# A change to a kernel

A Trainium2 kernel in Tile. Each change is traced through the code before it is run; then its result is given, and at the end why.

## The inputs

From the reference program:

~~~python
D_MODEL = 1024
BATCH = 1
SEQ = 512
DEPTH = 4
N_MIXERS = 3
CHUNK = 64
NORM_EPS = 1e-6
RET_HEADS = 4
RET_QK_DIM = D_MODEL // RET_HEADS
RET_V_DIM = 2 * D_MODEL // RET_HEADS
RET_IN = 2 * RET_HEADS * RET_QK_DIM + 2 * RET_HEADS * RET_V_DIM
ROPE_BASE = 10000.0
CONV_WIDTH = 31
GLA_HEADS = 4
GLA_K_DIM = D_MODEL // 2 // GLA_HEADS
GLA_V_DIM = D_MODEL // GLA_HEADS
GLA_IN = 2 * GLA_HEADS * GLA_K_DIM + 2 * GLA_HEADS * GLA_V_DIM
GLA_GATE_RANK = 16
GLA_GATE_NORMALIZER = 16.0
D_FF = 4 * D_MODEL
N_RET = (DEPTH + 2) // 3
N_CONV = (DEPTH + 1) // 3
N_GLA = DEPTH // 3
F32 = jnp.float32
kernel_name = "hybrid_retention_conformer_gla_encoder"
~~~

The reference program's inputs, by name, type and shape:

~~~text
x: float32 [1, 512, 1024]
positions: int32 [1, 512]
norm_gains: float32 [4, 4, 1024]
ret_w_in: float32 [2, 1024, 6144]
ret_decay_logit: float32 [2, 2, 4]
ret_w_out: float32 [2, 2048, 1024]
conv_w_in: float32 [1, 1024, 2048]
conv_b_in: float32 [1, 2048]
conv_w_dw: float32 [1, 31, 1024]
conv_b_dw: float32 [1, 1024]
conv_ln_gain: float32 [1, 1024]
conv_ln_bias: float32 [1, 1024]
conv_w_out: float32 [1, 1024, 1024]
conv_b_out: float32 [1, 1024]
gla_w_in: float32 [1, 1024, 3072]
gla_gate_w1: float32 [1, 2, 1024, 16]
gla_gate_w2: float32 [1, 2, 16, 512]
gla_gate_b: float32 [1, 2, 512]
gla_norm_gain: float32 [1, 256]
gla_w_out: float32 [1, 1024, 1024]
mlp_w_up: float32 [4, 1024, 4096]
mlp_w_down: float32 [4, 4096, 1024]
~~~

## The kernel

This version passes the check below. Parts that the changes do not touch are left out, as marked.

~~~python
from contextlib import ExitStack
import numpy as np
import concourse.bass as bass
import concourse.tile as tile
from concourse import mybir
from concourse._compat import with_exitstack
F32 = mybir.dt.float32
F32R = mybir.dt.float32r
I32 = mybir.dt.int32
U8 = mybir.dt.uint8
AF = mybir.ActivationFunctionType
# ... lines 12 to 17 stand in the diff
D = 1024
KD = D // P
DEPTH = 4
EPS = 1e-6
HEADS = 4
CW = 31
PAD = CW // 2
TP = T + 2 * PAD
HALVES = ((0, T // 2), (T // 2, T))
# ... lines 27 to 33 left out
_cols("gain", DEPTH * 4 * KD)
# ... lines 35 to 40 left out
_cols("gla_gate_b", 2 * HEADS)
_cols("gla_norm_gain", 2)
_cols("decay", 2 * 2 * HEADS)
_cols("inv_freq", 1)
INV_2PI = "0.15915494309189533576888376337251436203445964574046"
def _pieces(n):
    from fractions import Fraction
    rest = Fraction(INV_2PI)
    out = []
    for _ in range(n):
        e = 0
        while rest * Fraction(2) ** e < 2048:
            e += 1
        top = int(rest * Fraction(2) ** e)
        out.append(float(Fraction(top) / Fraction(2) ** e))
        rest -= Fraction(top) / Fraction(2) ** e
    return out
TURN = _pieces(5)
MAGIC = 12582912.0
# ... lines 60 to 73 stand in the diff
        K = self.K
        nc = K.nc
        i = self.loaded
# ... lines 77 to 87 stand in the diff
        while len(self.ready) < 1 + ahead and self.loaded < self.n:
# ... lines 89 to 106 stand in the diff
        self.acc = K.rp.tile([P, T], F32, name="acc", tag="acc", bufs=2)
        self.seen = {}
    def add(self, src, c, square=True, scale=1.0):
        K = self.K
        nc = K.nc
        a, b = c
        first = [h for h in HALVES if a <= h[0] and h[1] <= b and not self.seen.get(h)]
        if square:
            if first:
                nc.scalar.activation(self.acc[:, a:b], src, AF.Square, scale=scale)
            else:
                t = K.tmp()
                nc.scalar.activation(t[:, a:b], src, AF.Square, scale=scale)
                nc.vector.tensor_tensor(self.acc[:, a:b], self.acc[:, a:b], t[:, a:b], ALU.add)
        else:
            if first:
                nc.scalar.activation(self.acc[:, a:b], src, AF.Copy)
            else:
                nc.vector.tensor_tensor(self.acc[:, a:b], self.acc[:, a:b], src, ALU.add)
# ... lines 126 to 128 left out
    def mean(self, c):
        K = self.K
        a, b = c
        ps = K.st()
        K.nc.tensor.matmul(ps[:, a:b], lhsT=self.ones, rhs=self.acc[:, a:b], start=True, stop=True)
        return ps
class Close:
    def __init__(self, K, layer, which, nxt):
        self.K, self.layer, self.which, self.nxt = K, layer, which, nxt
# ... lines 138 to 143 left out
    def first(self, n, ps):
        self.K.nc.scalar.activation(self.y(n), ps, AF.Copy)
    def add(self, n, ps, c=(0, T)):
# ... lines 147 to 153 left out
    def half(self, c):
        K, nc = self.K, self.K.nc
        a, b = c
        if self.r is None:
            self.r = K.rp.tile([P, T], F32, name="ro", tag="ro", bufs=1)
            if self.nxt is not None:
                K.X = K.new_x()
        K.rsqrt(self.r, self.sum.mean(c), c)
        ts = {}
        with K.tc.manual_schedule(engines={DVE}):
            for k in range(KD + 2):
                if k < KD:
                    ts[k] = K.tmp()
                    nc.vector.scalar_tensor_tensor(ts[k][:, a:b], self.ys[k][:, a:b], K.gain(self.layer, self.which, k), self.r[:, a:b], ALU.mult, ALU.mult)
                if 1 <= k <= KD:
                    hk = K.h[k - 1][:, a:b]
                    nc.vector.tensor_tensor(hk, hk, ts[k - 1][:, a:b], ALU.add)
                    if self.nxt is None:
                        nc.sync.dma_start(K.out[(k - 1) * P:k * P, a:b], hk)
                    else:
                        K.split_hi(K.X[k - 1], hk, c, K.gain(*self.nxt, k - 1))
                if k >= 2 and self.nxt is not None:
                    K.split_lo(K.X[k - 2], K.h[k - 2][:, a:b], c, K.gain(*self.nxt, k - 2))
class Kern:
    def __init__(self, ctx, tc, xT, pos, cst, wst, out):
# ... lines 179 to 181 left out
        self.wbufs = 6
        pool = lambda n, **k: ctx.enter_context(tc.tile_pool(name=n, bufs=1, **k))
        self.cp = pool("cp")
        self.wp = pool("wp")
        self.hp = pool("hp")
        self.tp = pool("tp")
        self.rp = pool("rp")
        self.pp = pool("pp", space=PSUM)
# ... lines 190 to 201 stand in the diff
        def const(name, v, w=P):
            t = self.cp.tile([P, w], F32, name=name)
            nc.vector.memset(t, v)
            return t
        self.ones = {n: const(f"ones{n}", 1.0 / n) for n in (D, 512)}
        self.eps = const("eps", EPS, 1)
        self.onecol = const("onecol", 1.0 / P, 1)
    def after(self, us, fn):
        self.later.append([us, fn])
    def tick(self, us):
        for e in self.later:
            e[0] -= us
        while self.later and self.later[0][0] <= 0:
            self.later.pop(0)[1]()
    def flush(self):
        while self.later:
            self.later.pop(0)[1]()
    def col(self, name, i=0):
        c = _COLS[name] + i
        return self.cst[:, c:c + 1]
    def gain(self, layer, which, i):
        return self.col("gain", (layer * 4 + which) * KD + i)
    def tmp(self):
        return self.tp.tile([P, T], F32, name="tmp", tag="tmp", bufs=6)
    def ps(self):
        return self.pp.tile([P, T], F32, name="ps", tag="ps", bufs=7)
    def st(self):
        return self.pp.tile([P, T], F32, name="st", tag="st", bufs=1)
    def pair(self, pool, tag, bufs, w=T):
        hi = pool.tile([P, w], F32R, name=f"{tag}h", tag=tag, bufs=bufs)
        lo = pool.tile([P, w], F32R, name=f"{tag}l", tag=tag, bufs=bufs)
        return hi, lo
    def split_hi(self, pr, src, c=(0, T), scale=None):
        hi = pr[0][:, c[0]:c[1]]
        if scale is None:
            self.nc.scalar.activation(hi, src, AF.Copy)
        else:
            self.nc.scalar.activation(hi, src, AF.Identity, scale=scale)
    def split_lo(self, pr, src, c=(0, T), scale=None):
        hi, lo = pr[0][:, c[0]:c[1]].bitcast(F32), pr[1][:, c[0]:c[1]]
        if scale is None:
            self.nc.vector.tensor_tensor(lo, src, hi, ALU.subtract)
        else:
            self.nc.vector.scalar_tensor_tensor(lo, src, scale, hi, ALU.mult, ALU.subtract)
    def split(self, pr, src, c=(0, T), scale=None):
        self.split_hi(pr, src, c, scale)
        self.split_lo(pr, src, c, scale)
# ... lines 249 to 254 left out
    def rsqrt(self, out, ms, c=(0, T), seed=None):
        nc = self.nc
        a, b = c
        y = self.tmp()
        z = self.tmp()
        nc.scalar.activation(y[:, a:b], ms[:, a:b], AF.Abs_reciprocal_sqrt, bias=self.eps)
        nc.vector.scalar_tensor_tensor(z[:, a:b], ms[:, a:b], self.eps, y[:, a:b], ALU.add, ALU.mult)
        nc.vector.scalar_tensor_tensor(z[:, a:b], z[:, a:b], -0.5, y[:, a:b], ALU.mult, ALU.mult)
        nc.vector.scalar_tensor_tensor(out[:, a:b], z[:, a:b], 1.5, y[:, a:b], ALU.add, ALU.mult)
    def cut(self, X, c):
        return X[0][:, c[0]:c[1]], X[1][:, c[0]:c[1]]
    def new_x(self):
        return [self.pair(self.hp, "x", 2 * KD) for _ in range(KD)]
# ... lines 268 to 274 stand in the diff
        s = Sums(self, self.ones[D])
        self.r = self.rp.tile([P, T], F32, name="rx", tag="rx", bufs=1)
        for k in range(KD):
            s.add(self.h[k], (0, T))
        def finish():
            self.rsqrt(self.r, s.mean((0, T)))
            then()
        self.after(us, finish)
    def lead(self, n, evac, then=None):
        pan = self.W.group(n)
        pss = [self.ps() for _ in range(n)]
        for c in HALVES:
            for k in range(KD):
                for i in range(n):
                    self.mm3(pss[i][:, c[0]:c[1]], pan[i].blk(k), self.cut(self.X[k], c), k == 0, k == KD - 1)
            self.flush()
        self.W.fill(self.wbufs - n)
        def rest():
            if then is not None:
                then()
            for i in range(n):
                evac(i, pss[i], (0, T))
        self.norm(1.5, rest)
    def proj(self, X=None, ks=KD):
        X = self.X if X is None else X
        p = self.W.next()
        ps = self.ps()
        for k in range(ks):
            self.mm3(ps, p.blk(k), X[k], k == 0, k == ks - 1)
        return ps
    def trail(self, tiles, evac, close):
        for c in HALVES:
            for blocks, X, n in tiles:
                ps = self.ps()
                for k in range(len(X)):
# ... lines 310 to 321 stand in the diff
                    lo, hi = c
                    t = self.tmp()
                    nc.vector.scalar_tensor_tensor(t[:, lo:hi], ps[:, lo:hi], 0.0, self.r[:, lo:hi], ALU.max, ALU.mult)
                    nc.scalar.activation(t[:, lo:hi], t[:, lo:hi], AF.Square)
                    self.split(act[n], t[:, lo:hi], c)
                n0 = 0
                if b == 0:
                    n0 = 4
                    self.lead(n0, up)
                for n in range(n0, KD):
                    up(n, self.proj(), (0, T))
                def down(n, ps, c):
                    if b == 0:
                        close.first(n, ps)
                    else:
                        close.add(n, ps, c)
                n1 = KD - 4 if b == FB - 1 else KD
                for n in range(n1):
                    down(n, self.proj(act), (0, T))
                    if b == FB - 1:
                        close.done(n)
                if n1 < KD:
                    pan = self.W.group(4, 4)
                    self.trail([([pan[i].blk(k) for k in range(KD)], act, n1 + i) for i in range(4)], down, close)
# ... lines 346 to 389 left out
    def retention(self, layer, j, close):
        nc = self.nc
        with self.tc.tile_pool(name="ret", bufs=1) as rp:
# ... lines 393 to 409 left out
            dist = rp.tile([P, EW], F32, name="dist")
            disti = rp.tile([P, EW], I32, name="disti", tag="E", bufs=1)
            nc.gpsimd.iota(disti, pattern=[[1, EW]], base=-384, channel_multiplier=-1)
            nc.gpsimd.tensor_copy(dist, disti)
            rcol = rp.tile([P, HEADS], F32, name="rcol")
            def tokens():
                st = self.st()
                for t in range(T // P):
                    nc.tensor.matmul(st[:, t:t + 1], lhsT=self.r[:, t * P:(t + 1) * P], rhs=self.onecol, start=True, stop=True)
                nc.vector.tensor_copy(rcol, st[:, :HEADS])
            def turn():
                if layer == 0:
                    self.angles(rp, "po", 8, cr, sr)
                nc.vector.tensor_tensor(cr, cr, self.r, ALU.mult)
                nc.vector.tensor_tensor(sr, sr, self.r, ALU.mult)
            def values(h):
                pan = self.W.group(4)
                v = []
                pss = [self.ps() for _ in range(4)]
                for half in ((0, 1), (2, 3)):
                    for k in range(KD):
                        wb = pan[k // 2].blk(k % 2, T)
                        for t in half:
                            self.mm3(pss[t], self.cut(self.X[k], (t * P, (t + 1) * P)), wb, k == 0, k == KD - 1)
                    if h == 0:
                        self.flush()
                def rest():
                    for t in range(4):
                        v.append(self.pair(rp, "v", 8))
# ... lines 439 to 445 stand in the diff
            def rotated():
                out = []
                for _ in range(2):
                    pa, pb = self.proj(), self.proj()
                    for p1, p2, op in ((pa, pb, ALU.subtract), (pb, pa, ALU.add)):
                        t1, t2 = self.tmp(), self.tmp()
# ... lines 452 to 454 left out
                        o = self.pair(rp, "qk", 8)
                        self.split(o, t1)
                        out.append(o)
                return out[:2], out[2:]
            def gates():
                g = []
                for f in range(4):
                    ps = self.proj()
                    g.append(rp.tile([P, T], F32, name="o", tag="o", bufs=4))
                    nc.vector.tensor_tensor(g[f], ps, self.r, ALU.mult)
                    nc.scalar.activation(g[f], g[f], AF.Silu)
                return g
            def gated(o):
                og = []
                for f in range(4):
                    ps = self.proj()
                    t = self.tmp()
                    nc.vector.tensor_tensor(t, ps, self.r, ALU.mult)
                    nc.scalar.activation(t, t, AF.Silu)
                    nc.vector.tensor_tensor(o[f], o[f], t, ALU.mult)
                    og.append(self.pair(rp, "po", 8))
                    self.split(og[f], o[f])
                return og
            def decay(h):
                E = rp.tile([P, EW], F32, name="E", tag="E", bufs=1)
# ... lines 480 to 483 left out
            def scores(q, k, E):
                ps4 = []
                for s in range(4):
                    ps = self.ps()
                    for i in range(2):
                        self.mm3(ps, self.cut(k[i], (s * P, (s + 1) * P)), q[i], i == 0, i == 1)
                    ps4.append(ps)
                pr = []
                for s in range(4):
                    t = self.tmp()
                    o = 384 - s * P
                    nc.vector.scalar_tensor_tensor(t, ps4[s], 1.0 / 16.0, E[:, o:o + T], ALU.mult, ALU.mult)
                    p = self.pair(rp, "po", 8)
                    self.split(p, t)
                    pr.append(p)
                return pr
            def attend(v, pr, g=None):
# ... lines 501 to 506 left out
                for f in range(4):
                    s2.add(pss[f], (0, T))
                    if g is None:
                        o.append(rp.tile([P, T], F32, name="o", tag="o", bufs=4))
                        nc.scalar.activation(o[f], pss[f], AF.Copy)
                    else:
                        o.append(g[f])
                        nc.vector.tensor_tensor(o[f], pss[f], g[f], ALU.mult)
                og = []
                def finish():
                    ro = self.rp.tile([P, T], F32, name="ro", tag="ro", bufs=1)
                    self.rsqrt(ro, s2.mean((0, T)))
                    for f in range(4):
                        nc.vector.tensor_tensor(o[f], o[f], ro, ALU.mult)
                        if g is not None:
                            og.append(self.pair(rp, "po", 8))
                            self.split(og[f], o[f])
                self.after(3.0, finish)
                return o if g is None else og
            def project(h, og):
                for m in range(4):
                    p = self.W.next()
                    for i in range(2):
                        ps = self.ps()
                        for k in range(4):
                            self.mm3(ps, p.blk(4 * i + k), og[k], k == 0, k == 3)
                        if h == 0:
                            close.first(2 * m + i, ps)
# ... lines 535 to 540 stand in the diff
                q, k = rotated()
                if h == 0:
                    g = gates()
                else:
# ... lines 545 to 557 stand in the diff
                msum = Sums(self, self.ones[D])
                ident = cp.tile([P, P], F32, name="ident")
                nc.gpsimd.memset(ident, 1.0)
                nc.gpsimd.affine_select(ident, ident, pattern=[[-1, P]], compare_op=ALU.is_equal, fill=0.0, base=0, channel_multiplier=1)
                def inp(n, ps, c):
                    i, gate = n // 2, n % 2 == 0
                    lo, hi = c
                    t = self.tmp()
                    nc.vector.tensor_tensor(t[:, lo:hi], ps[:, lo:hi], self.r[:, lo:hi], ALU.mult)
                    if gate:
                        if i not in sg:
                            sg[i] = cp.tile([P, T], F32, name="sg", tag="sg", bufs=2)
                        nc.scalar.activation(sg[i][:, lo:hi], t[:, lo:hi], AF.Sigmoid, bias=self.col("conv_b_in", KD + i))
                    else:
# ... lines 572 to 575 left out
                        nc.vector.scalar_tensor_tensor(hc[i][:, PAD + lo:PAD + hi], t[:, lo:hi], self.col("conv_b_in", i), sg[i][:, lo:hi], ALU.add, ALU.mult)
                whi = cp.tile([P, KD * CW], F32R, name="wdh")
                wlo = cp.tile([P, KD * CW], F32, name="wdl")
                wall = self.cst[:, _COLS["conv_w_dw"]:_COLS["conv_w_dw"] + KD * CW]
                nc.vector.tensor_copy(whi, wall)
                nc.vector.tensor_tensor(wlo, wall, whi.bitcast(F32), ALU.subtract)
# ... lines 582 to 590 left out
                def diag_taps(i):
                    npe, _ = self.taps[i]
# ... lines 593 to 605 left out
                        o = co[i] if n == 0 else cp.tile([P, T], F32, name="pr", tag="pr", bufs=3)
# ... lines 607 to 666 left out
            with self.tc.tile_pool(name="outp", bufs=1) as zp:
# ... lines 668 to 670 left out
                for c in HALVES:
                    lo, hi = c
                    mean = msum.mean(c)
                    nc.scalar.activation(mu[:, lo:hi], mean[:, lo:hi], AF.Copy)
                    nc.scalar.activation(var[:, lo:hi], mean[:, lo:hi], AF.Square)
                    sq = vsum.mean(c)
                    nc.vector.tensor_tensor(var[:, lo:hi], sq[:, lo:hi], var[:, lo:hi], ALU.subtract)
                    self.rsqrt(rs, var, c)
                    for i in range(KD):
                        z = co[i][:, lo:hi]
                        nc.vector.tensor_tensor(z, z, mu[:, lo:hi], ALU.subtract)
                        nc.vector.tensor_tensor(z, z, rs[:, lo:hi], ALU.mult)
                        nc.scalar.activation(z, z, AF.Silu, scale=self.col("conv_ln_gain", i), bias=self.col("conv_ln_bias", i))
                        self.split(Z[i], z, c)
                def outp(n, ps, c):
                    lo, hi = c
                    nc.vector.tensor_scalar(close.y(n)[:, lo:hi], ps[:, lo:hi], self.col("conv_b_out", n), None, ALU.add)
                pan = self.W.group(4)
                pss = [self.ps() for _ in range(4)]
                for c in HALVES:
                    for k in range(KD):
                        for i in range(4):
                            self.mm3(pss[i][:, c[0]:c[1]], pan[i].blk(k), self.cut(Z[k], c), k == 0, k == KD - 1)
                for i in range(4):
                    outp(i, pss[i], (0, T))
                    close.done(i)
                pan = self.W.group(4, 4)
                self.trail([([pan[i].blk(k) for k in range(KD)], Z, 4 + i) for i in range(4)], outp, close)
    def gla(self, layer, close):
        nc = self.nc
        NB = T // P
        G16 = 1.0 / 16.0
        with self.tc.tile_pool(name="gla", bufs=1) as gp:
            reset = gp.tile([P, 6 * P], F32, name="reset", tag="qs", bufs=2)[:, :T]
            nc.gpsimd.memset(reset, 1.0)
            nc.gpsimd.memset(reset.rearrange("p (b t) -> p b t", t=P)[:, :, 0:1], 0.0)
            diff = gp.tile([P, P], I32, name="diff", tag="qd", bufs=2)
            nc.gpsimd.iota(diff, pattern=[[-1, P]], base=0, channel_multiplier=1)
            later = gp.tile([P, P], U8, name="later")
            nc.gpsimd.tensor_scalar(later, diff, 0, None, ALU.is_gt)
            rcol = gp.tile([P, NB], F32, name="rcol")
            def tokens():
                st = self.st()
                for t in range(NB):
                    nc.tensor.matmul(st[:, t:t + 1], lhsT=self.r[:, t * P:(t + 1) * P], rhs=self.onecol, start=True, stop=True)
                nc.vector.tensor_copy(rcol, st[:, :NB])
            u1 = self.pair(gp, "og", 8)
            q, k = [None] * HEADS, [None] * HEADS
            def plain(dst, ps, c, scale, tag, bufs):
                lo, hi = c
                if dst[0][dst[1]] is None:
                    dst[0][dst[1]] = gp.tile([P, T], F32, name=tag, tag=tag, bufs=bufs)
                t = dst[0][dst[1]]
                if scale is None:
                    nc.vector.tensor_tensor(t[:, lo:hi], ps[:, lo:hi], self.r[:, lo:hi], ALU.mult)
                else:
                    nc.vector.scalar_tensor_tensor(t[:, lo:hi], ps[:, lo:hi], scale, self.r[:, lo:hi], ALU.mult, ALU.mult)
                return t
            SC = float(P) ** -0.5
            def first(i, ps, c):
                if i == 0:
                    t = self.tmp()
                    nc.vector.tensor_tensor(t[:, c[0]:c[1]], ps[:, c[0]:c[1]], self.r[:, c[0]:c[1]], ALU.mult)
                    self.split(u1, t[:, c[0]:c[1]], c)
                elif i == 1:
                    plain((q, 0), ps, c, SC, "q", 1)
# ... lines 737 to 761 stand in the diff
                out = {}
                for d in range(2):
                    c, tot = cum[h, d]
                    D = gp.tile([P, NB + 1], F32, name="D", tag="D", bufs=2)
                    nc.scalar.activation(D[:, :NB], tot, AF.Exp, scale=G16)
                    nc.vector.tensor_tensor(D[:, NB:], D[:, 1:2], D[:, 2:3], ALU.mult)
                    mid = gp.tile([P, NB], F32, name="mid", tag="mid", bufs=2)
                    nc.vector.tensor_copy(mid, c[:, P // 2 - 1::P])
                    df = self.tmp()
                    nc.vector.tensor_tensor(blocks(df), blocks(c), mid.unsqueeze(2).to_broadcast([P, NB, P]), ALU.subtract)
                    e1, e2 = self.tmp(), self.tmp()
                    sgn = 1.0 if d == 0 else -1.0
                    nc.scalar.activation(e1, df, AF.Exp, scale=sgn * G16)
                    nc.scalar.activation(e2, df, AF.Exp, scale=-sgn * G16)
                    qd = gp.tile([P, T], F32, name="qd", tag="qd", bufs=2)
                    kd = gp.tile([P, T], F32, name="kd", tag="kd", bufs=2)
                    nc.vector.tensor_tensor(qd, q[h], e1, ALU.mult)
                    nc.vector.tensor_tensor(kd, k[h], e2, ALU.mult)
                    far, near = self.tmp(), self.tmp()
                    nc.vector.tensor_tensor(blocks(far[:, :3 * P]), tot[:, :3].unsqueeze(2).to_broadcast([P, 3, P]), blocks(c[:, :3 * P]), ALU.subtract)
                    nc.scalar.activation(far[:, :3 * P], far[:, :3 * P], AF.Exp, scale=G16)
                    nc.scalar.activation(near[:, :3 * P], c[:, P:], AF.Exp, scale=G16)
                    ks = gp.tile([P, 3 * P], F32, name="ks", tag="ks", bufs=2)
                    qs = gp.tile([P, 6 * P], F32, name="qs", tag="qs", bufs=2)
                    mul = lambda o, a, b: nc.vector.tensor_tensor(o, a, b, ALU.mult)
                    scl = lambda lo, i: nc.vector.tensor_scalar(qs[:, lo * P:(lo + 1) * P], qs[:, lo * P:(lo + 1) * P], D[:, i:i + 1], None, ALU.mult)
                    if d == 0:
                        mul(ks, k[h][:, :3 * P], far[:, :3 * P])
                        mul(qs[:, :3 * P], q[h][:, P:], near[:, :3 * P])
# ... lines 791 to 801 left out
            def scores(dec):
                mm = nc.tensor.matmul
                (qdf, kdf, qsf, ksf), (qdb, kdb, qsb, ksb) = dec[0], dec[1]
                blk = lambda t, i: t[:, i * P:(i + 1) * P]
                pd = self.ps()
                for s in range(NB):
                    mm(blk(pd, s), lhsT=blk(kdb, s), rhs=blk(qdb, s), start=True, stop=True)
                pr = []
                for s in range(NB):
                    ps = self.ps()
                    mm(blk(ps, s), lhsT=blk(kdf, s), rhs=blk(qdf, s), start=True, stop=True)
                    if s < 3:
                        a, n = ((0, 3), (3, 2), (5, 1))[s]
                        mm(ps[:, (s + 1) * P:], lhsT=blk(ksf, s), rhs=qsf[:, a * P:(a + n) * P], start=True, stop=True)
                    if s > 0:
                        a, n = ((5, 1), (3, 2), (0, 3))[s - 1]
                        mm(ps[:, :s * P], lhsT=blk(ksb, s - 1), rhs=qsb[:, a * P:(a + n) * P], start=True, stop=True)
                    t = self.tmp()
                    nc.scalar.activation(t, ps, AF.Copy)
                    nc.vector.copy_predicated(blk(t, s), later, blk(pd, s))
                    p = self.pair(gp, "p", 4)
                    self.split(p, t)
                    pr.append(p)
                return pr
            def values():
                pan = self.W.group(2)
                v = []
                for half in ((0, 1), (2, 3)):
                    pss = {t: self.ps() for t in half}
                    for kk in range(KD):
                        wb = pan[kk // 4].blk(kk % 4, 2 * P)
                        for t in half:
                            self.mm3(pss[t][:, :2 * P], self.cut(self.X[kk], (t * P, (t + 1) * P)), wb, kk == 0, kk == KD - 1)
                    for t in half:
                        o = self.pair(gp, "v", 8, 2 * P)
                        self.split(o, pss[t][:, :2 * P], (0, 2 * P), rcol[:, t:t + 1])
                        v.append(o)
                return v
            def attend(v, pr, g=None):
# ... lines 841 to 846 left out
                for f in range(2):
                    s2.add(pss[f], (0, T), scale=2.0)
                    if g is None:
                        o.append(gp.tile([P, T], F32, name="o", tag="o", bufs=2))
# ... lines 851 to 863 left out
                self.after(3.0, finish)
                return o if g is None else og
            def gates():
                g = []
                for f in range(2):
                    ps = self.proj()
                    g.append(gp.tile([P, T], F32, name="o", tag="o", bufs=2))
                    nc.vector.tensor_tensor(g[f], ps, self.r, ALU.mult)
                    nc.scalar.activation(g[f], g[f], AF.Silu)
                return g
            def gated(o):
                og = []
                for f in range(2):
                    ps = self.proj()
                    t = self.tmp()
                    nc.vector.tensor_tensor(t, ps, self.r, ALU.mult)
                    nc.scalar.activation(t, t, AF.Silu)
                    nc.vector.tensor_tensor(o[f], o[f], t, ALU.mult)
                    og.append(self.pair(gp, "og", 8))
                    self.split(og[f], o[f])
                return og
            def project(h, og):
                for m in range(2):
                    p = self.W.next()
                    for i in range(4):
                        ps = self.ps()
                        for kk in range(2):
                            self.mm3(ps, p.blk(2 * i + kk), og[kk], kk == 0, kk == 1)
                        if h == 0:
# ... lines 893 to 919 stand in the diff
                tiles.append((b, ogs[-2] + ogs[-1], n))
# ... lines 921 to 927 stand in the diff
            close = self.close(layer, 1, (layer, 2))
            if kind == 0:
                self.retention(layer, j, close)
            elif kind == 1:
                self.conv(layer, close)
            else:
                self.gla(layer, close)
            self.mlp(self.close(layer, 3, (layer + 1, 0) if layer + 1 < DEPTH else None))
        self.flush()
@with_exitstack
def kernel_body(ctx: ExitStack, tc: tile.TileContext, xT: bass.AP, pos: bass.AP, cst: bass.AP, wst: bass.AP, out: bass.AP):
    Kern(ctx, tc, xT, pos, cst, wst, out).run()
def _feat(W, n):
    return W[:, n * P:(n + 1) * P].reshape(KD, P, P).transpose(1, 0, 2).reshape(P, 8 * P)
def _retention_panels(w_in, w_out):
    qk, vd = D, 2 * D
    def values(h):
        c = 2 * qk + h * T
        return [w_in[2 * i * P:2 * (i + 1) * P, c:c + T].reshape(2, P, T).transpose(1, 0, 2).reshape(P, 8 * P) for i in range(4)]
    def heads(h):
        return [_feat(w_in[:, o:o + qk], 2 * h + i) for o in (0, qk) for i in range(2)]
    def gates(h, fs):
        return [_feat(w_in[:, 2 * qk + vd:], 4 * h + f) for f in fs]
    def outs(h, ms):
        r = w_out[h * T:(h + 1) * T]
        return [r[:, 2 * m * P:2 * (m + 1) * P].reshape(4, P, 2, P).transpose(1, 2, 0, 3).reshape(P, 8 * P) for m in ms]
    out = []
    for h in range(HEADS):
        out += values(h) + heads(h)
        if h > 0:
            out += outs(h - 1, range(4))
        out += gates(h, range(4))
    return out + outs(HEADS - 1, range(4))
# ... lines 961 to 965 left out
def _gla_panels(w_in, w1, w2, w_out):
# ... lines 967 to 974 left out
    k = lambda h: _feat(w_in[:, kd:], h)
    g = lambda i: _feat(w_in[:, 2 * kd + vd:], i)
    def values(h):
        c = 2 * kd + 2 * P * h
        return [w_in[4 * i * P:4 * (i + 1) * P, c:c + 2 * P].reshape(4, P, 2 * P).transpose(1, 0, 2).reshape(P, 8 * P) for i in range(2)]
    def outs(h):
# ... lines 981 to 992 stand in the diff
    for b in range(4):
        out += [_feat(w_up, KD * b + n) for n in range(KD)]
        out += [_feat(w_down[b * D:(b + 1) * D], n) for n in range(KD)]
    return out
def _per_feature(a):
    return a.reshape(-1, P).T
def kernel(**inputs):
# ... lines 1000 to 1003 left out
    xT = np.ascontiguousarray(a["x"][0].T)
    pos = np.ascontiguousarray(np.broadcast_to(a["positions"][0], (P, T)))
    half = P
    inv = (np.float64(10000.0) ** (-np.arange(half, dtype=np.float64) / half)).astype(f32)
    parts = [
# ... lines 1009 to 1015 left out
        _per_feature(a["gla_gate_b"][0]),
        _per_feature(a["gla_norm_gain"][0]),
        np.broadcast_to(a["ret_decay_logit"].reshape(1, -1), (P, 2 * 2 * HEADS)),
        inv.reshape(P, 1),
    ]
    cst = np.ascontiguousarray(np.concatenate(parts, axis=1))
# ... lines 1022 to 1035 left out
    for name, arr in (("xT", xT), ("pos", pos), ("cst", cst), ("wst", wst)):
        arrays[f"in_{name}_dram"] = arr
        args.append(nc.dram_tensor(f"in_{name}_dram", arr.shape, mybir.dt.from_np(arr.dtype), kind="ExternalInput").ap())
    args.append(nc.dram_tensor("out_0_dram", (D, T), F32, kind="ExternalOutput").ap())
# ... lines 1040 to 1043 left out
~~~

## The check

Each version is built for the chip and then run in the instruction-level simulator with its race detector on. The run must end, and the outputs must be finite and agree with the reference within bounds. A version can fail by a data race, a semaphore race, a deadlock, NaN or inf, wrong values, a read of memory that it has not written, or a refusal by the build. The simulator fills memory that was never written with NaN and refuses most reads of bytes that still belong to an earlier tile. Tile gives a tile its slot at its first write; tiles of one tag take their slots in the order in which the code first writes them, while other ready work may be reordered; a deadlock over slots is found when the kernel is built.

## Change 1, to the kernel above

~~~diff
--- before.py
+++ after.py
@@ -12,6 +12,7 @@
 ALU = mybir.AluOpType
 PSUM = bass.MemoryType.PSUM
 PE = mybir.EngineType.PE
+ACT = mybir.EngineType.Activation
 DVE = mybir.EngineType.DVE
 P = 128
 T = 512
@@ -60,14 +61,19 @@
 class Panel:
     def __init__(self, hi, lo):
         self.hi, self.lo = hi, lo
+        self.w = 8 * P // len(hi)
     def blk(self, i, w=P):
-        return self.hi[:, i * w:(i + 1) * w], self.lo[:, i * w:(i + 1) * w]
+        t, a = divmod(i * w, self.w)
+        return self.hi[t][:, a:a + w], self.lo[t][:, a:a + w]
 class Stream:
     def __init__(self, K, src, ahead):
         self.K, self.src, self.ahead = K, src, ahead
         self.n = src.shape[0]
         self.ready, self.loaded, self.at = [], 0, 0
         self.aside = {}
+    def ring(self):
+        K = self.K
+        return [[K.wp.tile([P, 8 * P], F32R, name=n, tag=n, bufs=K.wbufs)] for n in ("whi", "wlo")]
     def prep(self):
         if self.loaded >= self.n:
             return
@@ -77,11 +83,12 @@
         self.loaded += 1
         raw = K.wp.tile([P, 8 * P], F32, name="wraw", tag="wraw", bufs=3)
         nc.sync.dma_start(raw, self.src[i])
-        pool, bufs = self.aside.pop(i, (K.wp, K.wbufs))
-        hi = pool.tile([P, 8 * P], F32R, name="whi", tag="whi", bufs=bufs)
-        lo = pool.tile([P, 8 * P], F32R, name="wlo", tag="wlo", bufs=bufs)
-        nc.scalar.activation(hi, raw, AF.Copy)
-        nc.vector.tensor_tensor(lo, raw, hi.bitcast(F32), ALU.subtract)
+        hi, lo = self.aside.pop(i, self.ring)()
+        w = 8 * P // len(hi)
+        for j in range(len(hi)):
+            r = raw[:, j * w:(j + 1) * w]
+            nc.scalar.activation(hi[j], r, AF.Copy)
+            nc.vector.tensor_tensor(lo[j], r, hi[j].bitcast(F32), ALU.subtract)
         self.ready.append(Panel(hi, lo))
     def next(self, ahead=None):
         ahead = self.ahead if ahead is None else ahead
@@ -89,18 +96,21 @@
             self.prep()
         self.at += 1
         return self.ready.pop(0)
-    def keep(self, pool, first, n):
-        for i in range(n):
-            self.aside[self.at + first + i] = (pool, n)
+    def keep(self, first, allocs):
+        for i, fn in enumerate(allocs):
+            self.aside[self.at + first + i] = fn
     def fill(self, n):
         while len(self.ready) < n and self.loaded < self.n:
             self.prep()
     def group(self, n, ahead=0):
-        while len(self.ready) < n + ahead and self.loaded < self.n:
-            self.prep()
+        self.fill(n + ahead)
         self.at += n
         out, self.ready = self.ready[:n], self.ready[n:]
         return out
+def _spare(pool, tag, bufs, w=8 * P):
+    def alloc():
+        return [[pool.tile([P, w], F32R, name=f"w{tag}", tag=tag, bufs=bufs) for _ in range(8 * P // w)] for _ in range(2)]
+    return alloc
 class Sums:
     def __init__(self, K, ones):
         self.K, self.ones = K, ones
@@ -190,12 +200,10 @@
         self.dram_cos = tc.dram_tile([P, T], F32, name="dram_cos")
         self.dram_sin = tc.dram_tile([P, T], F32, name="dram_sin")
         self.cst = self.cp.tile([P, _NCOL], F32, name="cst")
-        nc.scalar.dma_start(self.cst, cst)
-        self.h = []
-        for k in range(KD):
-            t = self.hp.tile([P, T], F32, name="h", tag="h", bufs=KD)
-            (nc.sync if k % 2 == 0 else nc.scalar).dma_start(t, xT[k * P:(k + 1) * P, :])
-            self.h.append(t)
+        g = DEPTH * 4 * KD
+        nc.scalar.dma_start(self.cst[:, :g], cst[:, :g])
+        nc.gpsimd.dma_start(self.cst[:, g:], cst[:, g:])
+        self.h, self.xT = [], xT
         self.pos = pos
         self.W = Stream(self, wst, 3)
         self.later = []
@@ -268,7 +276,12 @@
     def first_norm(self):
         self.X = self.new_x()
         for k in range(KD):
-            self.split(self.X[k], self.h[k], scale=self.gain(0, 0, k))
+            t = self.hp.tile([P, T], F32, name="h", tag="h", bufs=KD)
+            self.nc.scalar.dma_start(t, self.xT[k * P:(k + 1) * P, :])
+            self.h.append(t)
+            self.split(self.X[k], t, scale=self.gain(0, 0, k))
+            if k % 2 == 0:
+                self.W.prep()
     def close(self, layer, which, nxt):
         return Close(self, layer, which, nxt)
     def norm(self, us, then):
@@ -310,12 +323,12 @@
                     self.mm3(ps[:, c[0]:c[1]], blocks[k], self.cut(X[k], c), k == 0, k == len(X) - 1)
                 evac(n, ps, c)
                 close.done(n, c)
-            self.after(3.0, lambda c=c: close.half(c))
+            self.after(3.0 if c[0] == 0 else 5.0, lambda c=c: close.half(c))
     def mlp(self, close):
         nc = self.nc
         FB = 4
         with self.tc.tile_pool(name="mlp", bufs=1) as mp:
-            self.W.keep(mp, FB * 2 * KD - 4, 4)
+            self.W.keep(FB * 2 * KD - 4, [_spare(mp, "w", 8)] * 4)
             for b in range(FB):
                 act = [self.pair(mp, "act", 2 * KD) for _ in range(KD)]
                 def up(n, ps, c):
@@ -439,7 +452,7 @@
                         self.split(v[t], pss[t], scale=rcol[:, t:t + 1])
                 if h == 0:
                     self.W.fill(self.wbufs - 4)
-                    self.norm(1.5, lambda: (tokens(), rest(), turn()))
+                    self.norm(6.0, lambda: (tokens(), rest(), turn()))
                 else:
                     rest()
                 return v
@@ -535,6 +548,7 @@
                         else:
                             close.add(2 * m + i, ps)
             og = None
+            self.W.keep(60, [_spare(rp, t, 8, T) for t in ("qk", "qk", "v", "v")])
             for h in range(HEADS):
                 v = values(h)
                 E = decay(h)
@@ -545,13 +559,13 @@
                     project(h - 1, og)
                 pr = scores(q, k, E)
                 og = attend(v, pr, g) if h == 0 else gated(attend(v, pr))
-            pan = self.W.group(4, 2)
+            pan = self.W.group(4, 4)
             tiles = [([pan[n // 2].blk(4 * (n % 2) + k) for k in range(4)], og, n) for n in range(KD)]
             self.trail(tiles, close.add, close)
     def conv(self, layer, close):
         nc = self.nc
         with self.tc.tile_pool(name="conv", bufs=1) as op:
-            self.W.keep(op, 3 * KD - 4, 4)
+            self.W.keep(3 * KD - 4, [_spare(op, "w", 8)] * 4)
             with self.tc.tile_pool(name="taps", bufs=1) as cp:
                 hc, sg = {}, {}
                 co = [None] * KD
@@ -737,25 +751,29 @@
                 elif i == 2:
                     plain((k, 0), ps, c, None, "k", 1)
             cum = {}
-            def log_gates(p, hs):
-                for h in hs:
+            def logits():
+                p = self.W.next()
+                for h in range(HEADS):
                     for d in range(2):
                         ps = self.ps()
                         self.mm3(ps, p.blk(d * HEADS + h), u1, True, True)
-                        b = self.col("gla_gate_b", d * HEADS + h)
-                        m, l = self.tmp(), self.tmp()
-                        nc.vector.tensor_scalar(m, ps, b, 0.0, ALU.add, ALU.min)
-                        nc.scalar.activation(l, ps, AF.Abs, bias=b)
-                        nc.scalar.activation(l, l, AF.Exp, scale=-1.0)
-                        nc.scalar.activation(l, l, AF.Ln, bias=1.0)
-                        nc.vector.tensor_tensor(m, m, l, ALU.subtract)
                         c = gp.tile([P, T], F32, name="c", tag="c", bufs=8)
-                        nc.vector.tensor_tensor_scan(c, reset, m, 0.0, ALU.mult, ALU.add)
-                        tot = gp.tile([P, NB], F32, name="tot", tag="tot", bufs=8)
-                        nc.vector.tensor_copy(tot, c[:, P - 1::P])
-                        if d == 1:
-                            nc.vector.tensor_tensor(c, c, m, ALU.subtract)
-                        cum[h, d] = (c, tot)
+                        nc.scalar.activation(c, ps, AF.Identity, bias=self.col("gla_gate_b", d * HEADS + h))
+                        cum[h, d] = c
+            def log_gates(h):
+                for d in range(2):
+                    c = cum[h, d]
+                    l = self.tmp()
+                    nc.scalar.activation(l, c, AF.Abs)
+                    nc.scalar.activation(l, l, AF.Exp, scale=-1.0)
+                    nc.scalar.activation(l, l, AF.Ln, bias=1.0)
+                    nc.vector.scalar_tensor_tensor(l, c, 0.0, l, ALU.min, ALU.subtract)
+                    nc.vector.tensor_tensor_scan(c, reset, l, 0.0, ALU.mult, ALU.add)
+                    tot = gp.tile([P, NB], F32, name="tot", tag="tot", bufs=4)
+                    nc.vector.tensor_copy(tot, c[:, P - 1::P])
+                    if d == 1:
+                        nc.vector.tensor_tensor(c, c, l, ALU.subtract)
+                    cum[h, d] = (c, tot)
             def blocks(t):
                 return t.rearrange("p (b t) -> p b t", t=P)
             def decays(h):
@@ -893,27 +911,36 @@
                             close.first(4 * m + i, ps)
                         else:
                             close.add(4 * m + i, ps)
+            def following(h):
+                plain((q, h + 1), self.proj(), (0, T), SC, "q", 1)
+                plain((k, h + 1), self.proj(), (0, T), None, "k", 1)
             ogs = []
-            self.lead(3, first, tokens)
-            for h in range(HEADS):
-                if h == 0:
-                    v = values()
-                    wg = self.W.next()
-                    log_gates(wg, (0,))
-                else:
-                    plain((q, h), self.proj(), (0, T), SC, "q", 1)
-                    plain((k, h), self.proj(), (0, T), None, "k", 1)
-                dec = decays(h)
-                if 0 < h < HEADS - 1:
-                    project(h - 1, ogs[h - 1])
-                if h > 0:
-                    v = values()
-                else:
-                    g = gates()
-                    log_gates(wg, range(1, HEADS))
-                pr = scores(dec)
-                ogs.append(attend(v, pr, g) if h == 0 else gated(attend(v, pr)))
-            pan = self.W.group(4, 2)
+            self.W.keep(30, [_spare(gp, "c", 8, T), _spare(gp, "c", 8, T)])
+            with self.tc.manual_schedule(engines={ACT}):
+                self.lead(3, first, tokens)
+                v = values()
+                logits()
+                nc.scalar.preload_act_table_set("natural_log_exp_and_others")
+                log_gates(0)
+                dec = decays(0)
+                g = gates()
+                for h in range(HEADS):
+                    if h > 0:
+                        v = values()
+                    if 0 < h < HEADS - 1:
+                        project(h - 1, ogs[h - 1])
+                    if h == 0:
+                        following(h)
+                    pr = scores(dec)
+                    o = attend(v, pr, g if h == 0 else None)
+                    if h > 0 and h + 1 < HEADS:
+                        following(h)
+                    if h + 1 < HEADS:
+                        nc.scalar.preload_act_table_set("natural_log_exp_and_others")
+                        log_gates(h + 1)
+                        dec = decays(h + 1)
+                    ogs.append(o if h == 0 else gated(o))
+            pan = self.W.group(4, 4)
             tiles = []
             for n in range(KD):
                 b = [pan[2 * i + n // 4].blk(2 * (n % 4) + kk) for i in range(2) for kk in range(2)]
@@ -921,7 +948,7 @@
             self.trail(tiles, close.add, close)
     def run(self):
         self.taps = [(0, 10)] * 2 + [(8, 10)] * 2 + [(12, 10)] * 2 + [(20, 0)] * 2
-        self.shift_at = 30.0
+        self.shift_at = 36.0
         self.first_norm()
         for layer in range(DEPTH):
             kind, j = layer % 3, layer // 3
@@ -981,12 +1008,13 @@
         r = w_out[2 * P * h:2 * P * (h + 1)]
         return [r[:, 4 * m * P:4 * (m + 1) * P].reshape(2, P, 4, P).transpose(1, 2, 0, 3).reshape(P, 8 * P) for m in range(2)]
     out = [_feat(w1p, 0), q(0), k(0)] + values(0) + [w2p.reshape(P, 8 * P)]
-    for h in range(HEADS):
-        if h > 0:
-            out += [q(h), k(h)]
-        if 0 < h < HEADS - 1:
-            out += outs(h - 1)
-        out += (values(h) if h > 0 else []) + [g(2 * h), g(2 * h + 1)]
+    gates = lambda h: [g(2 * h), g(2 * h + 1)]
+    out += gates(0) + [q(1), k(1)]
+    for h in range(1, HEADS):
+        out += values(h)
+        if h < HEADS - 1:
+            out += outs(h - 1) + [q(h + 1), k(h + 1)]
+        out += gates(h)
     return out + outs(HEADS - 2) + outs(HEADS - 1)
 def _mlp_panels(w_up, w_down):
     out = []
~~~

### Trace

1. Hunks in order.
- `ACT` is named.
- `Panel` holds lists of tiles, and `blk` divides by tile width.
- `Stream.ring`, `prep`, `keep`, `group` and `_spare`: a panel may land in a tag of another pool.
- The `cst` load is split over the scalar and gpsimd queues. The `h` loads move to `first_norm`, with a `W.prep()` on even k.
- Delays: 3.0 becomes 5.0 for the second half in `trail`, 1.5 becomes 6.0 in retention, and `shift_at` goes from 30 to 36.
- Retention, conv and mlp `keep` calls; retention places four panels in `qk` and `v`; `group(4, 4)`.
- GLA: `log_gates` splits into `logits()` plus a per-head `log_gates(h)`. Tag `tot` drops to 4 bufs. The head loop is reordered under `manual_schedule(engines={ACT})`, with table preloads. Two of the last four panels go into tag `c`.
- `_gla_panels` is reordered.

2. Panels. A ring panel has `len(hi)` = 1, so `self.w` = 1024 and `divmod(i * w, 1024)` gives tile 0 at the old offset. A spare panel of width T has two tiles with `self.w` = 512. Block i = 3 lies at 384 in tile 0, block 4 at 0 in tile 1, and block 7 at 384 in tile 1. `prep` writes `raw[:, 0:512]` and `raw[:, 512:1024]` to the same two tiles. No block straddles a boundary.

3. First loads. Is `cst` read before it is written? `g` = 4·4·8 = 128 columns, and the two DMAs cover `[:g]` and `[g:]`, so every column has a writer, and Tile orders each reader behind it. `h` is appended in `first_norm` before `norm` reads it. Four early `prep()` calls use four of six ring slots; `wraw` has 3 slots, each freed by its own two readers. This closes.

4. Retention spare panels. One head takes 4 values, 4 heads and 4 gates panels, and heads 1 to 3 add 4 outs: 12 + 48 = 60. So `keep(60, ...)` names the last four outs. In head 3, gates are panels 56 to 59. With ahead 3, the `next()` that takes 57 loads 60 into `qk`, and the one that takes 59 loads 62 into `v`. `scores` (3) and `attend` (3) are already issued by then, so those slots' last readers come earlier in the code. Each panel takes 2 + 2 tiles, so two fill the 8 slots. `group(4, 4)` then puts only panels 64 to 67 into the ring: four of six.

5. GLA panel order. `lead` takes 0 to 2, `values` 3 and 4, `logits` 5, gates 6 and 7, `following(0)` 8 and 9. Head 1 takes values 10 and 11, outs(0) 12 and 13, q and k 14 and 15, gates 16 and 17. Head 2 takes 18 to 25 likewise, and head 3 takes 26 to 29. The host list gives gates(0), q(1), k(1), then `values(h)`, `outs(h - 1)`, q and k of h + 1, `gates(h)`. They agree, and `keep(30, ...)` names outs(2). Those load when panel 28 is taken, after `decays(3)` has read the last `c`. This closes.

6. Tags `q` and `k`, one slot each. `following(0)` writes q(1) after `decays(0)`; `following(1)` writes q(2) after `decays(1)`, which ended head 0's trip. `qd`, `kd` and `ks` have two slots, and `decays(h + 1)` follows `scores(h)`. `tot` has four: head 2's pair reuses head 0's, whose readers are in `decays(0)`. So far every new tile waits only on earlier code.

7. Tag `qs`, also two slots. Is it the same? It has one more tile: `reset = gp.tile([P, 6 * P], F32, name="reset", tag="qs", bufs=2)[:, :T]`, first written by the gpsimd memset. Slots by hand: `reset` takes slot 0. `decays(0)` with d = 0 writes its `qs` in slot 1. With d = 1 a third tile is needed, so either slot 0 or slot 1 must be released. Slot 1 is held by `qsf` until `scores(0)` reads it. Slot 0 is held by `reset` until its last reader.

8. Who reads `reset`? `nc.vector.tensor_tensor_scan(c, reset, l, 0.0, ALU.mult, ALU.add)` in `log_gates(h)`, for h = 0, 1, 2 and 3. `log_gates(1)` stands at the end of trip h = 0, after `pr = scores(dec)` and `attend`; `log_gates(3)` stands in trip h = 2. So slot 0 is released only after the scan of head 3.

9. Did the earlier form have that wait as well? There `log_gates(wg, range(1, HEADS))` also stood after `decays(0)`, but before `scores(dec)`, and nothing it consumed came from `qs`. Its inputs were the panel, `u1`, PSUM and `tmp` slots ahead of those in `scores`. Ready vector work could go ahead of the blocked `qs` write, and the last scan released `reset`. The wait was there, but no cycle.

10. Can `log_gates(1)` to `log_gates(3)` now run ahead of the blocked write? Their `c` values exist since `logits()`. But each begins with `l = self.tmp()` and `nc.scalar.activation(l, c, AF.Abs)`.
- ACT runs in code order inside `manual_schedule(engines={ACT})`, and `scores(0)` puts `nc.scalar.activation(t, ps, AF.Copy)` before that Abs.
- Tag `tmp` has six slots first written in code order, so `l` also follows the `t` tiles of `scores(0)`.

11. Does `scores(0)` need the blocked tile? It unpacks `(qdb, kdb, qsb, ksb)` from `dec[1]`, and for s = 1 issues `mm(ps[:, :s * P], lhsT=blk(ksb, s - 1), rhs=qsb[:, a * P:(a + n) * P], ...)`. `qsb` is the d = 1 `qs`; the lines that fill it for d = 1 are left out, but its allocation and this read are printed. The Copy of `ps` for s = 1 reads that matmul's output.

12. The cycle: the write of `qs` (head 0, d = 1) waits for `reset` to be released. That release waits for the scans of heads 1 to 3. The scan of head 1 waits for its Abs on ACT, which waits behind the Copy for s = 1. That Copy waits for the matmul on `qsb`, which waits for the write. Releasing slot 1 instead also needs the `scores(0)` matmuls with `qsf`. Those for s = 1 and 2 have `ps` tiles and could issue, but tiles of a tag rotate, and even with slot 1 freed by all `qsf` reads the question deserves a test.

13. That test: could `qsf` be fully read first? Its readers are in trips s = 0, 1 and 2, and the matmul for `qsb` at s = 1 stands on PE between them. `pd` also precedes them but needs only `qdb` and `kdb`. If PE work were reordered, slot 1 might free and let `qsb` in; then head 1's `qs` pair would still need two slots in `decays(1)` while `reset` keeps one until `log_gates(3)`. `decays(1)` d = 1 then meets the same choice before `scores(1)`. Escape would need such reordering in every head, while same-tag release in rotation names slot 0, so the cycle stands.

14. Remaining places. `logits` uses one `c` per head and direction, 8 in all. `AF.Identity` with a column bias and `scalar_tensor_tensor` with `ps`-free inputs have legal operands. The nested DVE manual schedule from a pending `close.half` has no printed line against it.

15. Weighing. Data order, panel indices and tile coverage close. The one fault is the slot of `reset`, whose readers moved behind work that needs its slot. It depends on no run-time timing, so the forecast is a deadlock over slots in tag `qs`, found while the kernel is built, in layer 2.

Verdict before the run: it deadlocks (chance of passing: 5 in 100).

### Result

The version deadlocked.

~~~text
DeadlockException: Deadlock detected!
Tile q_11741 (needed by I-11742, InstTensorScalarPtr from kernel.py::741) is waiting for a slot of tag 'q' (without tag= or offset=, a tile's tag is its name) of pool 'gla' (bufs=1); all of that tag's slots are held by q_11397.
Tile qs_11634 (needed by I-11636, InstTensorTensor from kernel.py::804) is waiting for a slot of tag 'qs' (without tag= or offset=, a tile's tag is its name) of pool 'gla' (bufs=2); all of that tag's slots are held by qs_11605, reset_11116.
Tile wraw_12121 (needed by I-12122, InstDMACopy from kernel.py::85) is waiting for a slot of tag 'wraw' (without tag= or offset=, a tile's tag is its name) of pool 'wp' (bufs=3); all of that tag's slots are held by wraw_12067, wraw_12073, wraw_12079.
If the tiles on a line above must be live at the same time, raise bufs= for their tag or give some of them another tag.
  line 1068, in kernel: with tile.TileContext(nc, schedule_with_timeline_sim=True) as tc, tc.manual_schedule(engines={mybir.EngineType.PE}):
~~~

## Trying a fix

Steps 7 to 12 found this: `qs_11634` (line 804, bufs=2) is head 0's d = 1 tile, blocked by `qs_11605`, its d = 0 tile, and `reset_11116`. The lines for `q_11741` and `wraw_12121` follow from it. `reset` needs a tag that spares a slot through `log_gates(3)`.

~~~diff
--- before.py
+++ after.py
@@ -716,5 +716,5 @@
         G16 = 1.0 / 16.0
         with self.tc.tile_pool(name="gla", bufs=1) as gp:
-            reset = gp.tile([P, 6 * P], F32, name="reset", tag="qs", bufs=2)[:, :T]
+            reset = gp.tile([P, T], F32, name="reset", tag="og", bufs=8)
             nc.gpsimd.memset(reset, 1.0)
             nc.gpsimd.memset(reset.rearrange("p (b t) -> p b t", t=P)[:, :, 0:1], 0.0)
~~~

Both `qs` slots now serve the two directions. In `og`, `reset`, `u1` and head 0's pairs make seven of eight; `project` frees each earlier head's four, and `reset` ends before head 2's `gated`, so heads 2 and 3 fill eight. The pool does not grow. The risks are allocation by strict rotation, which could meet `reset` in head 1, and a later fault hidden so far in the ACT order. Chance of passing: 77 in 100.

The patched version passed the check.

The pass confirms that `reset` in `qs` was the fault. It does not show the eight-slot count: head 0's four `og` tiles in it rest on lines left out of `attend`, and `u1` is last read in `logits()`, before those four are written, so seven is only an upper bound. The patch cures the fault, though it was not run on a chip, and keeps the change whole. It gives up slack in `og` until the last scan. Untested, a third `qs` slot would cost 3 KiB per partition.

## Why change 1 failed

A tile needs a free slot of its tag, and a held slot frees only after its last use. Freeing `qsf` is no way out either: with PE in code order, its matmul for s = 2 stands behind the blocked `qsb` matmul of s = 1. Before the change, the later heads' scans came before `scores(dec)`, so they could free `reset` first.

On a chip. The build stops while the instructions are being ordered, so no program exists and nothing reaches a chip.

The trace in hindsight. Steps 7, 8 and the cycle in step 12 decided it. Steps 9, 12 and 13 also hold false statements. Step 12: "Those for s = 1 and 2 have `ps` tiles and could issue"; with PE in code order the one for s = 2 cannot. Step 9: "nothing it consumed came from `qs`"; the old scan read `reset`, a `qs` tile, though already written. Step 13: "same-tag release in rotation names slot 0", like step 12's "tiles of a tag rotate"; the message lists both holders, and any freed slot would serve. The patched version's pass agrees, since head 1's `og` tiles would in rotation likely have met `reset`. Step 13's "in every head" is also too wide: `decays(3)` comes after `log_gates(3)`, which reads `reset` last. The trace left PE order open; the message shows it fixed. Step 11 rested on left-out d = 1 lines, which the message supports. Step 6 rightly placed the write of q(1) after `decays(0)`, but the forecast did not name `q` or `wraw` among the stuck tags.

To carry over. When reads of a long-lived tile move later, check whether it shares a tag, then count that tag's simultaneous tiles and ask whether its last reader now stands behind work that needs a slot of that tag.
